# A change to a kernel

A Trainium2 kernel in raw Bass. Each change is traced through the code before it is run; then its result is given, and at the end why.

## The inputs

From the reference program:

~~~python
D_MODEL = 1024
BATCH = 1
SEQ = 1024
DEPTH = 1
DEC_BATCH = 1
DEC_SEQ = 64
PAST_LEN = 512
CHUNK = 64
HEAD_DIM = 64
A_HEADS = 8
A_KV = 2
IDX_HEADS = 4
IDX_DIM = 64
TOPK_MAX = 256
Q_BLOCK = 128
B_HEADS = 8
B_KV = 2
WINDOW = 128
W_CHUNKS = WINDOW // CHUNK
A_WIDTH = A_HEADS * HEAD_DIM
B_WIDTH = B_HEADS * HEAD_DIM
N_BUCKETS = 32
MAX_DISTANCE = 1024
EPS = 1e-6
NEG = -1e30
COL_NAMES = ('a_q', 'a_k', 'a_v', 'a_z', 'i_q', 'i_k', 'i_w', 'b_q', 'b_k', 'b_v', 'b_z', 'g_a', 'g_b')
COL_SIZES = (A_WIDTH, A_KV * HEAD_DIM, A_KV * HEAD_DIM, A_WIDTH, IDX_HEADS * IDX_DIM, IDX_DIM, IDX_HEADS,
             B_WIDTH, B_KV * HEAD_DIM, B_KV * HEAD_DIM, B_WIDTH, D_MODEL, D_MODEL)
IN_WIDTH = sum(COL_SIZES)
kernel_name = 'hybrid_dsa_swa_stream_step'
_drawn_inputs = setup_inputs
def setup_inputs(seed: int = 0) -> dict:
    key = jax.random.key(seed)
    ks = jax.random.split(key, 22)
    f32 = jnp.float32
    def nrm(k, shape, s=1.0):
        return s * jax.random.normal(k, shape, f32)
    wc = min(WINDOW, PAST_LEN)
    return {
        'x_prompt': nrm(ks[0], (BATCH, SEQ, D_MODEL)),
        'x_sample': nrm(ks[1], (DEC_BATCH, DEC_SEQ, D_MODEL)),
        'cache_a_k': nrm(ks[2], (DEPTH, DEC_BATCH, PAST_LEN, A_KV, HEAD_DIM)),
        'cache_a_v': nrm(ks[3], (DEPTH, DEC_BATCH, PAST_LEN, A_KV, HEAD_DIM)),
        'cache_a_ik': nrm(ks[4], (DEPTH, DEC_BATCH, PAST_LEN, IDX_DIM)),
        'cache_b_k': nrm(ks[5], (DEPTH, DEC_BATCH, wc, B_KV, HEAD_DIM)),
        'cache_b_v': nrm(ks[6], (DEPTH, DEC_BATCH, wc, B_KV, HEAD_DIM)),
        'c_prompt': nrm(ks[7], (BATCH, D_MODEL)),
        'c_sample': nrm(ks[8], (DEC_BATCH, D_MODEL)),
        'norm_g': 1.0 + nrm(ks[9], (DEPTH, D_MODEL), 0.05),
        'w_ada': nrm(ks[10], (DEPTH, D_MODEL, 3 * D_MODEL), 0.5 * D_MODEL ** -0.5),
        'b_ada': nrm(ks[11], (DEPTH, 3 * D_MODEL), 0.01),
        'w_in': nrm(ks[12], (DEPTH, D_MODEL, IN_WIDTH), D_MODEL ** -0.5),
        'a_q_norm': 1.0 + nrm(ks[13], (DEPTH, HEAD_DIM), 0.05),
        'a_k_norm': 1.0 + nrm(ks[14], (DEPTH, HEAD_DIM), 0.05),
        'b_q_norm': 1.0 + nrm(ks[15], (DEPTH, HEAD_DIM), 0.05),
        'b_k_norm': 1.0 + nrm(ks[16], (DEPTH, HEAD_DIM), 0.05),
        'b_sinks': nrm(ks[17], (DEPTH, B_HEADS)),
        'rel_bias': nrm(ks[18], (N_BUCKETS, A_HEADS + B_HEADS), 0.5),
        'w_oa': nrm(ks[19], (DEPTH, A_WIDTH, D_MODEL), A_WIDTH ** -0.5),
        'w_ob': nrm(ks[20], (DEPTH, B_WIDTH, D_MODEL), B_WIDTH ** -0.5),
        'w_out': nrm(ks[21], (DEPTH, D_MODEL, D_MODEL), D_MODEL ** -0.5),
    }
def setup_inputs(seed=0):
    import zlib
    import numpy as np
    out = dict(_drawn_inputs(seed))
    spreads = {}
    factors = {'cache_a_k': 5.068,
     'cache_a_v': 3.998,
     'cache_a_ik': 4.492,
     'b_ada': 4.099,
     'a_q_norm': 8.0,
     'b_q_norm': 43.38,
     'b_sinks': 64.0,
     'rel_bias': 6.302}
    for name, (base, spread) in spreads.items():
        noise = np.random.default_rng([zlib.crc32(name.encode()), seed]).standard_normal(out[name].shape)
        drawn = base * np.exp(spread * noise) if base else spread * noise
        out[name] = jnp.asarray(drawn.astype(out[name].dtype))
    for name, factor in factors.items():
        out[name] = (out[name] * factor).astype(out[name].dtype)
    return out
~~~

## The kernel

This version passes the check below. Parts that the changes do not touch are left out, as marked.

~~~python
import concourse.bass as bass
from concourse import mybir
from contextlib import ExitStack
F32 = mybir.dt.float32
F32R = mybir.dt.float32r
BF16 = mybir.dt.bfloat16
I32 = mybir.dt.int32
ALU = mybir.AluOpType
ACT = mybir.ActivationFunctionType
AX = mybir.AxisListType
D = 1024
KD = D // 128
SEQ, DEC, PAST, WIN = 1024, 64, 512, 128
TOK = SEQ + DEC
NT = SEQ // 128 + 1
SAMPLE = NT - 1
HD = 64
CHUNK = 64
IDX_W = 4 * HD + HD + 4
NAT_W = 1536
CW = 512
GROUPS = [(0, 384), (384, 384), (768, 320)]
NEG_BIG = 1e30
TAKEN = -3.0e38
KSEL, KSEL_S = 256, (PAST + DEC) // 4
BIAS_L = 1151
EPS = 1e-6
SBUF0 = 16512
def rows_of(t):
    return DEC if t == SAMPLE else 128
def keys_of(t):
    return PAST + DEC if t == SAMPLE else 128 * (t + 1)
def keys_b(t):
    return WIN + DEC if t == SAMPLE else (128 if t == 0 else 256)
def build_program(nc, t):
    ctx = ExitStack()
    with ctx:
        def at(name, shape, dt, offset):
            return nc.alloc_sbuf_tensor_at(name, shape, dt, offset=SBUF0 + offset)
        def sem(name):
            return ctx.enter_context(nc.semaphore(name))
        PS = ctx.enter_context(nc.psum_tensor("PS", [128, 8, 512], F32))
        def bank(b):
            return PS[:, b, :]
        HH = at("HH", [128, KD, TOK], F32R, 0)
        HL = at("HL", [128, KD, TOK], F32R, 34816)
        WB = 69632
        WH = [at(f"WH{i}", [128, KD, CW], F32R, WB + 32768 * i) for i in range(2)]
        WL = [at(f"WL{i}", [128, KD, CW], F32R, WB + 32768 * i + 16384) for i in range(2)]
        RAW = at("RAW", [128, 4, CW], F32, WB + 65536)
        XB = WB + 65536 + 8192
        XT = at("XT", [128, KD, TOK], F32, XB)
        IQT = at("IQT", [128, 4, TOK], F32R, XB)
        IKT = at("IKT", [128, 2, SEQ], F32R, XB + 17408)
        IKTS = at("IKTS", [128, 2, PAST + DEC], F32R, XB + 25600)
        STG2 = at("STG2", [128, 2, CW], F32, XB + 30208)
        STG = at("STG", [128, 3, CW], F32, XB)
        ZS = at("ZS", [128, 2, 384], F32, XB + 6144)
        ZC = at("ZC", [128, 2, 384], F32, XB + 9216)
        MASK = at("MASK", [128, 5184], BF16, XB + 24448)
        SCB = XB + 34816
        SC = at("SC", [128, 4800], F32, SCB)
        SM = SCB + 19200
        XNAT = [at(f"XN{i}", [128, D], F32, WB + 4096 * i) for i in range(8)] + \
               [at("XN8", [128, D], F32, 61440)]
        WADA = [at(f"WADA{k}", [128, 3 * D], F32, 12288 * k) for k in range(5)] + \
               [at(f"WADA{k}", [128, 3 * D], F32, WB + 32768 + 12288 * (k - 5)) for k in (5, 6)] + \
               [at("WADA7", [128, 3 * D], F32, SCB)]
        ONEH = at("ONEH", [32, BIAS_L], F32, WB + 32768 + 24576)
        BV = at("BV", [16, BIAS_L], F32, SCB + 12288)
        SQJ = at("SQJ", [128, D], F32, 65536)
        MROW = at("MROW", [2, 2 * D], F32, 61440)
        MROWG = at("MROWG", [2, D], F32, WB + 32768 + 24576)
        off = [SM]
        def small(name, shape, dt=F32):
            n = 1
            for s in shape[1:]:
                n *= s
            n *= 2 if dt == BF16 else 4
            h = at(name, shape, dt, off[0])
            off[0] += (n + 31) // 32 * 32
            return h
        IDF = small("IDF", [128, 128])
        IDR = small("IDR", [128, 128], F32R)
        IDB = small("IDB", [128, 128], BF16)
        GAM = small("GAM", [128, 4, HD])
        SINK = small("SINK", [128, 8])
        NSINK = small("NSINK", [128, 8])
        CS = small("CS", [128, KD, 2])
        CG = small("CG", [128, KD, 2])
        CSIL = small("CSIL", [128, KD, 2])
        NG = small("NG", [128, KD])
        BADA = small("BADA", [128, 24])
        RELB = small("RELB", [32, 16])
        MOD = small("MOD", [128, 24, 2])
        SCL = small("SCL", [128, KD, 2])
        SS = small("SS", [128, NT])
        RV = small("RV", [128, NT])
        RI = small("RI", [128, NT], I32)
        RT = small("RT", [128, NT])
        RY = small("RY", [128, NT])
        IW = small("IW", [128, NT, 4])
        GROW = small("GROW", [16, 128])
        M8 = small("M8", [128, 2, 8])
        NM = small("NM", [128, 2, 8])
        DEN = small("DEN", [128, 2, 8])
        ES = small("ES", [128, 2, 8])
        SD = small("SD", [128, 8])
        RDEN = small("RDEN", [128, 8])
        IN2 = [at(f"IN{i}", [128, 6, 2, HD], F32R, off[0] + 3072 * i) for i in range(2)]
        NIDX = at("NIDX", [128, 2, IDX_W], F32, off[0] + 6144)
        CIK = at("CIK", [128, 4, HD], F32, off[0] + 6144 + 2624)
        SSQ = at("SSQ", [128, NT * 20], F32, off[0] + 9792)
        RVQ = at("RVQ", [128, NT * 20], F32, off[0])
        RIQ = at("RIQ", [128, NT * 20], I32, off[0] + 768)
        RTQ = at("RTQ", [128, NT * 20], F32, off[0] + 1536)
        RYQ = at("RYQ", [128, NT * 20], F32, XB + 23552)
        assert SBUF0 + off[0] + 9792 + 720 <= 229344, off[0]
        BTA = at("BTA", [128, 8, 1024], F32, 0)
        BTB = at("BTB", [128, 8, 256], F32, 32768)
        KTA = at("KTA", [128, 2, 2, SEQ], F32R, 40960)
        KTAS = at("KTAS", [128, 2, 2, PAST + DEC], F32R, 57344)
        QKV = at("QKV", [128, 2, NAT_W], F32, WB)
        QS = at("QS", [128, 16, 2, HD], F32R, WB + 12288)
        KS = at("KS", [128, 4, 4, HD], F32R, WB + 20480)
        QT = [at("QT0", [128, 16, 128], F32R, WB + 24576), at("QT1", [128, 16, 128], F32R, WB + 65536)]
        BT0 = at("BT0", [128, 8, 128], F32, WB + 65536)
        VA0 = at("VA0", [128, 128], F32, SCB + 18432)
        KTB = at("KTB", [128, 2, 2, SEQ], F32R, 102400)
        KTBS = at("KTBS", [128, 2, 2, WIN + DEC], F32R, 118784)
        VA = at("VA", [128, 8, 128], F32, 121856)
        VAS = at("VAS", [128, 5, 128], F32, 125952)
        VB = at("VB", [128, 8, 128], F32, 128512)
        VBS = at("VBS", [128, 2, 128], F32, 132608)
        XNB = at("XNB", [128, 20, HD], F32, XB + 6144)
        XG = at("XG", [128, 20, HD], F32, XB + 12288)
        LG = [at("LG0", [128, 1024], F32, XB), at("LG1", [128, 1024], F32, XB + 17408)]
        ATTN = [at("ATTN0", [128, 512], F32, XB + 4096), at("ATTN1", [128, 512], F32, 67584)]
        PB = [at("PB0", [128, 1024], F32, SCB), at("PB1", [128, 1024], F32, SCB + 4096), at("PB2", [128, 1024], F32, off[0] + 4096)]
        ZT = at("ZT", [128, 4, 128], F32, XB + 21504)
        PT = at("PT", [128, 2, 1024], F32, SCB + 8192)
        KSC = at("KSC", [128, 2, 4, HD], F32R, SCB + 16384)
        ATS = at("ATS", [128, 2, 4, 128], F32, off[0])
        CK = at("CK", [128, 5, 128], F32, off[0] + 8192)
        ZH = at("ZH", [128, KD, TOK], F32R, 0)
        ZL = at("ZL", [128, KD, TOK], F32R, 34816)
        MH = at("MH", [128, KD, TOK], F32R, 69632)
        ML = at("ML", [128, KD, TOK], F32R, 104448)
        ZST = [at(f"ZST{g}", [128, KD, GROUPS[g][1]], F32, (WB, WB + 12288, 122880)[g]) for g in range(3)]
        WOH = [at("WOH0", [128, KD, 128], F32R, 135168), at("WOH1", [128, KD, 128], F32R, XB)]
        WOL = [at("WOL0", [128, KD, 128], F32R, 139264), at("WOL1", [128, KD, 128], F32R, XB + 4096)]
        ORAW = at("ORAW", [128, 2, KD, 128], F32, XB + 8192)
        GT = at("GT", [128, 3, 2, 384], F32, XB + 16384)
        TM = at("TM", [128, 2, 3, 384], F32, XB + 25600)
        GATE = at("GATE", [128, 2, D], F32, SCB)
        YW = 256
        NYC = D // YW
        UH = [at("UH0", [128, KD, YW], F32R, SCB + 8192)] + \
             [at(f"UH{i}", [128, KD, YW], F32R, 16384 * (i - 1)) for i in range(1, NYC)]
        UL = [at("UL0", [128, KD, YW], F32R, off[0])] + \
             [at(f"UL{i}", [128, KD, YW], F32R, 16384 * (i - 1) + 8192) for i in range(1, NYC)]
        UQ = [at("UQ0", [128, 2, YW], F32, SCB + 16384), at("UQ1", [128, 2, YW], F32, off[0] + 8192)]
        URAW = [at(f"URAW{i}", [128, KD, YW], F32, XB + 8192 * i) for i in range(2)]
        XR = at("XR", [128, 3, YW], F32, 57344)
        YT = at("YT", [128, 3, YW], F32, 57344 + 3072)
        YO = at("YO", [128, 3, YW], F32, 57344 + 6144)
        snat = nc.dram_tensor("snat", [TOK, NAT_W], F32).ap()
        gz = nc.dram_tensor("gz", [3 * D, TOK], F32).ap()
        attd = nc.dram_tensor("attd", [D, TOK], F32).ap()
        btad = nc.dram_tensor("btad", [128, 8, 1024], F32).ap()
        btbd = nc.dram_tensor("btbd", [128, 8, 256], F32).ap()
        bvd = nc.dram_tensor("bvd", [16, BIAS_L], F32).ap()
        gated = nc.dram_tensor("gated", [2 * KD, 128], F32).ap()
# ... lines 174 to 196 left out
        gated_out = sem("gated_out")
# ... lines 198 to 249 left out
        uq_in = [sem(f"uq_in{i}") for i in range(2)]
# ... lines 251 to 254 left out
        ow_lo = sem("ow_lo")
# ... lines 256 to 259 left out
        m_lo = sem("m_lo")
        gate_in = sem("gate_in")
        uraw_in = [sem(f"uraw_in{i}") for i in range(2)]
        u_hi = sem("u_hi")
        u_lo = sem("u_lo")
# ... lines 265 to 268 left out
        y_out = [sem(f"y_out{i}") for i in range(3)]
        SOFF = {}
        o = 0
        for tt in range(2, NT):
            SOFF[tt] = o
            o += keys_of(tt)
        MOFF = {}
        o = 0
        for tt in range(NT):
            MOFF[tt] = o
            o += keys_of(tt)
        PARTS = [(0, 256), (256, 640), (640, TOK)]
        def tcols(tt):
            return slice(128 * tt, 128 * tt + rows_of(tt))
        CHUNKS = [("idx", 0, IDX_W)]
# ... lines 284 to 286 left out
        NCH = len(CHUNKS)
        PIECES = []
# ... lines 289 to 293 left out
        NP = len(PIECES)
        PEND = [len([1 for c, _, _ in PIECES if c <= e]) for e in range(NCH)]
        ZP = [p for p, (c, j, w) in enumerate(PIECES) if w[0] == "z"]
        NAT0 = 4
        STG_Q = [p - NT for p in range(NP)]
        NST = [len([q for q in STG_Q if q >= 0 and q % 3 == i]) for i in range(3)]
        W_FIRST = 4
        def ibank(i):
            return (0, 1, 4, 5)[i] if i < NAT0 else 0
        def pbank(p):
            return (1, 1, 1, 1, 1, 0, 1, 0, 1)[p] if p < NT else (p - 7) % 4
        ITEMS = NT + PAST // 128
        EARLY_ROUNDS = 8
        SCORED = [tt for tt in range(2, NT)]
        SHEADS = [(tt, h) for tt in SCORED for h in range(4)]
        UNITS = [(tt, br, h) for tt in range(NT) for br in range(2) for h in range(8)]
        NU = len(UNITS)
        OPROJ = [(0, 0), (0, 1), (1, 0), (1, 1), (0, 2), (1, 2)] + [(j, g) for j in range(2, KD) for g in range(3)]
        def unit_keys(u):
            tt, br, _ = UNITS[u]
            return keys_b(tt) if br else keys_of(tt)
        S0, S1 = -23, NU + 9
        TP = {s: [] for s in range(S0, S1)}
# ... lines 317 to 320 left out
        for tt in range(NT):
# ... lines 322 to 330 left out
        TQ = [(s, x) for s in range(S0, S1) for x in TP[s]]
        TIDX = {x: q for q, (_, x) in enumerate(TQ)}
        EARLY_T = 4
        assert all(TQ[n][1] == ("Q", 0, n) for n in range(EARLY_T))
        PREP0 = {16 * (tt - 1): tt for tt in range(NT)}
        CACHE_STEP = {16 * (2 + i): i for i in range(5)}
        LOAD_AT, NORM_AT, SPLIT_AT = -7, -5, 2
        def prep(s, after):
            return PREP0.get(s - after)
        def k_stores(tt):
            return tt + 1 + (tt >= SAMPLE - 1) + (tt >= SAMPLE)
        EV = []
# ... lines 343 to 349 left out
        def evacs(q):
            return EV[:q + 1].count("V"), EV[:q + 1].count("S")
        def wait_evacs(eng, q):
            v, a = evacs(q)
            if v:
                eng.wait_ge(tev_dve, v)
            if a:
                eng.wait_ge(tev_act, a)
        def wait_evac(eng, q):
            eng.wait_ge(tev_dve if EV[q] == "V" else tev_act, evacs(q)[EV[q] == "S"])
        def last_t(u):
            return TIDX[("P", u, (unit_keys(u) + 511) // 512 - 1)]
# ... lines 362 to 399 left out
        def rsqrt_chain(link, out, ss, v, i, tmp, scale):
            link(nc.vector.tensor_scalar(v, ss, scale, EPS, ALU.mult, ALU.add))
            link(nc.vector.tensor_scalar(i, v.bitcast(I32), 1, None, ALU.arith_shift_right))
            link(nc.vector.tensor_scalar(i, i, -1.0, float(0x5F3759DF), ALU.mult, ALU.add))
            for step in range(3):
                y = out if step else i.bitcast(F32)
                link(nc.vector.tensor_tensor(tmp, y, y, ALU.mult))
                link(nc.vector.tensor_tensor(tmp, tmp, v, ALU.mult))
                link(nc.vector.tensor_scalar(tmp, tmp, -0.5, 1.5, ALU.mult, ALU.add))
                link(nc.vector.tensor_tensor(out, y, tmp, ALU.mult))
        w_all_v = t["w_all"].rearrange("(k p) n -> p k n", p=128)
        N_SMALL = 7
        block = ctx.enter_context(nc.Block())
        @block.sync
        def _(sp):
            def raw_load(n):
                c, k = n // KD, n % KD
                if c >= NCH:
                    return
                if n >= 4:
                    sp.wait_ge(lo_done, n - 3)
                _, c0, cw = CHUNKS[c]
                sp.dma_start(RAW[:, n % 4, 0:cw], w_all_v[:, k, c0:c0 + cw]).then_inc(raw_in[n % 4], 16)
            def wada_load(k):
                sp.dma_start(WADA[k][:], t["w_ada"][128 * k:128 * (k + 1), :]).then_inc(wada_in[k], 16)
            def xn_load(tt):
                src = t["x_sample"] if tt == SAMPLE else t["x_prompt"][tcols(tt), :]
                sp.dma_start(XNAT[tt][0:rows_of(tt), :], src).then_inc(x_in[tt], 16)
# ... lines 428 to 521 left out
            def o_load(j):
                if j >= KD:
                    return
                if j >= 2:
                    sp.wait_ge(ow_lo, j - 1)
                sp.dma_start(ORAW[:, j % 2, :, :], wo_v[:, :, 128 * j:128 * (j + 1)]).then_inc(oraw_in[j % 2], 16)
            def z_load(g):
                for i in range(2):
                    sp.wait_ge(att_out[i], 16 * min(3 * (g + 1), NT))
                g0, gn = GROUPS[g]
                sp.dma_start(ZST[g][:], att_v[:, :, g0:g0 + gn]).then_inc(z_in[g], 16)
            def g_load(i):
                j, g = OPROJ[i]
                g0, gn = GROUPS[g]
                for b in range(2):
                    sp.dma_start(GT[:, i % 3, b, 0:gn], gz[D * (1 + b) + 128 * j:D * (1 + b) + 128 * (j + 1), g0:g0 + gn]).then_inc(g_in[i % 3], 16)
            def early_loads():
                sp.wait_ge(qs_lo, NT)
                sp.wait_ge(tr_pe, TIDX[("K", SAMPLE, 1)] + 1)
                sp.wait_ge(k_out, 16 * k_stores(SAMPLE))
                sp.wait_ge(xn4_ready, NT)
                z_load(0)
                z_load(1)
                for j in range(2):
                    o_load(j)
            for s in range(S0, S1):
# ... lines 548 to 555 left out
                if tt is not None and tt >= 2:
                    sp.wait_ge(xg_ready, tt - 1)
                    sp.dma_start(QKV[0:rows_of(tt), tt % 2, :], snat[tcols(tt), :]).then_inc(qkv_in[tt % 2], 16)
                if s % 8 == 0 and 8 <= s < NU + 8:
                    g = s // 8 - 1
                    if g >= 1:
                        wait_evac(sp, TIDX[("A", (g - 1) // 2, (g - 1) % 2)])
                    sp.dma_start(ZT[:, :, 0:rows_of(g // 2)],
                                 gz[512 * (g % 2):512 * (g % 2) + 512, tcols(g // 2)].rearrange("(b p) n -> p b n", p=128)).then_inc(zt_in, 16)
                tt = prep(s, SPLIT_AT)
                if tt is not None:
# ... lines 567 to 583 left out
            for i in range(3 * KD):
# ... lines 585 to 589 left out
                if i == 6:
                    sp.wait_ge(gated_out, 16)
                    for b in range(2):
                        sp.dma_start(GATE[:, b, :], bass.AP(gated.tensor, 128 * b, [[0, 128], [256, KD], [1, 128]])).then_inc(gate_in, 16)
                if g == 2:
                    o_load(j + 2)
                if g == 1 and 2 <= j < 6:
                    q = j - 2
                    if q >= 2:
                        sp.wait_ge(u_lo, 2 * (q - 1))
                    sp.dma_start(UQ[q % 2][:], wout_v[:, 2 * q:2 * q + 2, 0:YW]).then_inc(uq_in[q % 2], 16)
            sp.wait_ge(o_pe, 3 * KD)
            def u_load(c):
                if c >= 3:
                    sp.wait_ge(u_lo, KD * (c - 1))
                sp.dma_start(URAW[c % 2][:], wout_v[:, :, YW * c:YW * (c + 1)]).then_inc(uraw_in[c % 2], 16)
            def x_load(i):
                if i >= NYC * NT:
                    return
                c, tt = i // NT, i % NT
                if i >= 3:
                    sp.wait_ge(y_add, i - 2)
                src = t["x_sample"] if tt == SAMPLE else t["x_prompt"][tcols(tt), :]
                sp.dma_start(XR[0:rows_of(tt), i % 3, :], src[:, YW * c:YW * (c + 1)]).then_inc(xr_in[i % 3], 16)
            for i in range(3):
                x_load(i)
            u_load(1)
            u_load(2)
            for i in range(NYC * NT):
                c, tt = i // NT, i % NT
                if i == NT + 4:
                    u_load(3)
                x_load(i + 3)
                sp.wait_ge(y_add, i + 1)
                dst = t["y_sample"] if tt == SAMPLE else t["y_prompt"][tcols(tt), :]
                sp.dma_start(dst[:, YW * c:YW * (c + 1)], YO[0:rows_of(tt), i % 3, :]).then_inc(y_out[i % 3], 16)
            for i in range(3):
                sp.wait_ge(y_out[i], 16 * NYC * NT // 3)
# ... lines 628 to 631 left out
        def u_low(pool, c):
            for k in range(KD):
                pool.wait_ge(u_hi, KD * c + k + 1)
                nc.gpsimd.tensor_tensor(UL[c][:, k, :], URAW[c % 2][:, k, :], UH[c][:, k, :].bitcast(F32), ALU.subtract).then_inc(u_lo, 1)
        @block.gpsimd
        def _(pool):
            def w_lo(n):
                c, k = n // KD, n % KD
                if c >= NCH:
                    return
                cw = CHUNKS[c][2]
                pool.wait_ge(hi_done, n + 1)
                nc.gpsimd.tensor_tensor(WL[c % 2][:, k, 0:cw], RAW[:, n % 4, 0:cw],
                                        WH[c % 2][:, k, 0:cw].bitcast(F32), ALU.subtract).then_inc(lo_done, 1)
            for n in range(KD):
                w_lo(n)
            pool.wait_ge(mod_pe, 1)
            for n in range(KD, KD + W_FIRST):
                w_lo(n)
            for i in range(ITEMS):
                slot = IN2[i % 2]
                r = rows_of(i) if i < NT else 128
                pool.wait_ge(idx_hi, i + 1)
                if i < NT:
                    nc.gpsimd.tensor_tensor(slot[0:r, 0:4, 1, :], NIDX[0:r, i % 2, 0:256].rearrange("p (h d) -> p h d", h=4),
# ... lines 657 to 668 left out
            for p, (c, j, w) in enumerate(PIECES):
                if c == 1:
                    continue
                if w[0] == "z":
                    z = ZP.index(p)
                    q = STG_Q[p]
                    gn = GROUPS[w[2]][1]
                    pool.wait_ge(piece_ev, p + 1)
                    pool.wait_ge(stg_out[q % 3], 16 * (q // 3))
                    nc.gpsimd.tensor_tensor(STG[:, q % 3, 0:gn], ZS[:, z % 2, 0:gn], ZC[:, z % 2, 0:gn], ALU.mult).then_inc(z_pool, 1)
                if j < KD:
                    w_lo(KD * (c + 1) + j)
            pool.wait_ge(z_pool, len(ZP))
            pool.wait_ge(rms_ready, 1)
            for s in range(S0, S1):
                tt = prep(s, NORM_AT)
                if tt is not None:
                    r = rows_of(tt)
                    q = QKV[0:r, tt % 2, :]
                    pool.wait_ge(qkv_in[tt % 2], 16 * (tt // 2 + 1))
                    for g, (c0, h0, n) in enumerate(((0, 0, 8), (512, 8, 2), (768, 10, 8), (1280, 18, 2))):
                        last = nc.gpsimd.tensor_tensor(
                            XG[0:r, h0:h0 + n, :], q[:, c0:c0 + 64 * n].rearrange("p (h d) -> p h d", h=n),
                            GAM[0:r, g:g + 1, :].broadcast_to([r, n, HD]), ALU.mult)
                    last.then_inc(xg_ready, 1)
                    pool.wait_ge(xg_ready, tt + 1)
                    if tt >= 1:
                        pool.wait_ge(k_out, 16 * k_stores(tt - 1))
                        pool.wait_ge(qs_lo, tt)
                    nc.gpsimd.tensor_tensor(XNB[0:r, :, :], XG[0:r, :, :],
                                            RYQ[0:r, 20 * tt:20 * tt + 20].unsqueeze(2).broadcast_to([r, 20, HD]), ALU.mult).then_inc(xn4_ready, 1)
                tt = prep(s, SPLIT_AT)
                if tt is not None:
                    r = rows_of(tt)
                    pool.wait_ge(qs_hi, tt + 1)
                    for br in range(2):
                        nc.gpsimd.tensor_tensor(QS[0:r, 8 * br:8 * br + 8, 1, :], XNB[0:r, 10 * br:10 * br + 8, :],
# ... lines 706 to 711 left out
                if s in CACHE_STEP:
                    i = CACHE_STEP[s]
                    pool.wait_ge(cache_hi, i + 1)
                    for b in range(2):
                        last = nc.gpsimd.tensor_tensor(KSC[:, :, 2 + b, :], CK[:, i, :].rearrange("p (h d) -> p h d", h=2),
                                                       KSC[:, :, 0, :].bitcast(F32), ALU.subtract)
                    last.then_inc(cache_lo, 1)
            for j in range(2):
                pool.wait_ge(ow_hi, j + 1)
                nc.gpsimd.tensor_tensor(WOL[j % 2][:], ORAW[:, j % 2, :, :], WOH[j % 2][:].bitcast(F32), ALU.subtract).then_inc(ow_lo, 1)
            for i in range(3 * KD):
                j, g = OPROJ[i]
                g0, gn = GROUPS[g]
                pool.wait_ge(m_hi, i + 1)
                nc.gpsimd.tensor_tensor(ML[:, j, g0:g0 + gn], TM[:, i % 2, 2, 0:gn], MH[:, j, g0:g0 + gn].bitcast(F32), ALU.subtract).then_inc(m_lo, 1)
                if g == 2 and j + 2 < KD:
                    pool.wait_ge(ow_hi, j + 3)
                    nc.gpsimd.tensor_tensor(WOL[j % 2][:], ORAW[:, j % 2, :, :], WOH[j % 2][:].bitcast(F32), ALU.subtract).then_inc(ow_lo, 1)
                if g == 1 and 2 <= j < 6:
                    q = j - 2
                    pool.wait_ge(u_hi, 2 * (q + 1))
                    nc.gpsimd.tensor_tensor(UL[0][:, 2 * q:2 * q + 2, :], UQ[q % 2][:], UH[0][:, 2 * q:2 * q + 2, :].bitcast(F32), ALU.subtract).then_inc(u_lo, 2)
            u_low(pool, 1)
            for i in range(NYC * NT):
                c, tt = i // NT, i % NT
                if tt == 4 and c + 2 < NYC:
                    u_low(pool, c + 2)
                r = rows_of(tt)
                pool.wait_ge(y_mul, i + 1)
                pool.wait_ge(xr_in[i % 3], 16 * (i // 3 + 1))
                if i >= 3:
                    pool.wait_ge(y_out[i % 3], 16 * (i // 3))
                nc.gpsimd.tensor_tensor(YO[0:r, i % 3, :], YT[0:r, i % 3, :], XR[0:r, i % 3, :], ALU.add).then_inc(y_add, 1)
        @block.scalar
        def _(act):
            def w_hi(n):
                c, k = n // KD, n % KD
                if c >= NCH:
                    return
                cw = CHUNKS[c][2]
                act.wait_ge(raw_in[n % 4], 16 * (n // 4 + 1))
                if k == 0 and c == 2:
                    act.wait_ge(idx_pe, NT)
                if k == 0 and c >= 3:
                    act.wait_ge(piece_pe, PEND[c - 2])
                nc.scalar.activation(WH[c % 2][:, k, 0:cw], RAW[:, n % 4, 0:cw], ACT.Copy).then_inc(hi_done, 1)
            act.wait_ge(c_in, 16)
            nc.scalar.activation(CG[:], CS[:], ACT.Sigmoid).then_inc(c_sig, 1)
            for q in range(2 * NT):
# ... lines 761 to 763 left out
                nc.scalar.activation(XT[:, 4 * half:4 * half + 4, tcols(tt)],
                                     bank(q % 2).rearrange("p (k n) -> p k n", k=4)[:, :, 0:r], ACT.Copy).then_inc(xt_evac, 1)
            for n in range(KD):
                w_hi(n)
            act.wait_ge(ada_done, 1)
            nc.scalar.copy(MROW[:, D:2 * D], PS[0:2, 4:6, :].rearrange("p b n -> p (b n)")).then_inc(mrow_act, 1)
            def idx_out(i):
                r = rows_of(i)
                act.wait_ge(idx_pe, i + 1)
                if i >= 2:
                    act.wait_ge(ik_out[i % 2], 16 * (i // 2))
                    act.wait_ge(idx_lo, i - 1)
                nc.scalar.activation(NIDX[0:r, i % 2, :], bank(ibank(i))[0:r, 0:IDX_W], ACT.Copy).then_inc(idx_evac, 1)
            for part, (a, b) in enumerate(PARTS):
                if part == 2:
                    idx_out(0)
                for k in range(KD):
                    act.wait_ge(h_ready, KD * part + k + 1)
                    nc.scalar.activation(HH[:, k, a:b], XT[:, k, a:b], ACT.Copy).then_inc(hh_done, 1)
                    if part == 1:
                        w_hi(KD + k)
            def relus(tt):
                for h in range(4):
                    n = SHEADS.index((tt, h))
                    r, nk = rows_of(tt), keys_of(tt)
                    act.wait_ge(score_pe, n + 1)
                    v = PS[0:r, 4 + 2 * (n % 2):6 + 2 * (n % 2), :].rearrange("p b n -> p (b n)")[:, 0:nk]
                    nc.scalar.activation(v, v, ACT.Relu, scale=HD ** -0.5 * 0.5).then_inc(relu_done, 1)
            def nat_evac(c, j, p):
                r = rows_of(j)
                dst = STG2[0:r, p % 2, :] if c == 1 else STG[0:r, STG_Q[p] % 3, :]
                if c == 1 and p >= 2:
                    act.wait_ge(stg2_out[p % 2], 16 * (p // 2))
                nc.scalar.activation(dst, bank(pbank(p))[0:r, :], ACT.Copy).then_inc(nat_copied, 1)
                act.wait_ge(nat_copied, p + 1)
                blocks = [b for b in range(8) if (8 * (c - 1) + b) % 12 < 10]
# ... lines 800 to 837 left out
            def high_parts(tt):
                r = rows_of(tt)
                act.wait_ge(xn4_ready, tt + 1)
                if tt >= 1:
                    act.wait_ge(tr_pe, TIDX[("K", tt - 1, 1)] + 1)
                    act.wait_ge(qs_lo, tt)
                for b in range(2):
                    nc.scalar.activation(QS[0:r, 8 * b:8 * b + 8, 0, :], XNB[0:r, 10 * b:10 * b + 8, :], ACT.Copy)
                    for d in range(2):
                        last = nc.scalar.activation(KS[0:r, 2 * b:2 * b + 2, d, :], XNB[0:r, 10 * b + 8:10 * b + 10, :], ACT.Copy)
                last.then_inc(qs_hi, 1)
            def bias_table(j):
                if j < 4:
                    cols, dst, first = slice(256 * j, 256 * j + 256), btad, 127 + 256 * j
                else:
                    cols, dst, first = slice(0, 256), btbd, 8 * BIAS_L + 895
                act.wait_ge(bvd_out, 16)
                nc.scalar.dma_start(dst[:, :, cols].rearrange("p h j -> h p j"),
                                    bass.AP(bvd.tensor, first, [[BIAS_L, 8], [-1, 128], [1, 256]])).then_inc(bias_out, 16)
# ... lines 857 to 883 left out
            def attention_high(g, half):
                g0, gn = GROUPS[g]
                act.wait_ge(z_in[g], 16)
                ks = slice(4 * half, 4 * half + 4)
                nc.scalar.activation(ZH[:, ks, g0:g0 + gn], ZST[g][:, ks, :], ACT.Copy).then_inc(az_hi, 1)
            for s in range(S0, S1):
                if s == 0:
# ... lines 891 to 906 left out
                if s == NU - 3:
                    act.wait_ge(oraw_in[0], 16)
                    act.wait_ge(qk_pe, NU - 16)
                    nc.scalar.activation(WOH[0][:], ORAW[:, 0, :, :], ACT.Copy).then_inc(ow_hi, 1)
                if s in (NU - 1, NU + 1):
                    act.wait_ge(min_done, NU - 8)
# ... lines 913 to 931 left out
            act.wait_ge(oraw_in[1], 16)
            nc.scalar.activation(WOH[1][:], ORAW[:, 1, :, :], ACT.Copy).then_inc(ow_hi, 1)
            for i in range(3 * KD):
                j, g = OPROJ[i]
                g0, gn = GROUPS[g]
                act.wait_ge(m_dve, i + 1)
                nc.scalar.activation(MH[:, j, g0:g0 + gn], TM[:, i % 2, 2, 0:gn], ACT.Copy).then_inc(m_hi, 1)
                if i == 1:
                    for half in range(2):
                        attention_high(2, half)
                if g == 2 and j + 2 < KD:
                    act.wait_ge(oraw_in[j % 2], 16 * (j // 2 + 2))
                    act.wait_ge(o_pe, i + 1)
                    nc.scalar.activation(WOH[j % 2][:], ORAW[:, j % 2, :, :], ACT.Copy).then_inc(ow_hi, 1)
                if g == 1 and 2 <= j < 6:
                    q = j - 2
                    act.wait_ge(uq_in[q % 2], 16 * (q // 2 + 1))
                    nc.scalar.activation(UH[0][:, 2 * q:2 * q + 2, :], UQ[q % 2][:], ACT.Copy).then_inc(u_hi, 2)
            for c in range(1, NYC):
                act.wait_ge(uraw_in[c % 2], 16 * ((c + 1) // 2))
                for k in range(KD):
                    nc.scalar.activation(UH[c][:, k, :], URAW[c % 2][:, k, :], ACT.Copy).then_inc(u_hi, 1)
        @block.vector
        def _(dve):
            V = nc.vector
            steps = [0]
            def link(ins):
                steps[0] += 1
                ins.then_inc(dve_step, 1)
                dve.wait_ge(dve_step, steps[0])
# ... lines 962 to 995 left out
            def h_low(part, k):
                a, b = PARTS[part]
                dve.wait_ge(hh_done, KD * part + k + 1)
                V.tensor_tensor(HL[:, k, a:b], XT[:, k, a:b], HH[:, k, a:b].bitcast(F32), ALU.subtract).then_inc(hl_done, 1)
            def idx_high(i):
                r = rows_of(i)
                slot = IN2[i % 2]
                if i >= 2:
                    dve.wait_ge(idx_t, i - 1)
                dve.wait_ge(idx_evac, i + 1)
                V.tensor_copy(slot[0:r, 0:4, 0, :], NIDX[0:r, i % 2, 0:256].rearrange("p (h d) -> p h d", h=4))
                V.tensor_copy(IW[0:r, i, :], NIDX[0:r, i % 2, 320:324])
                V.tensor_copy(slot[0:r, 4, :, :], NIDX[0:r, i % 2, 256:320].unsqueeze(1).broadcast_to([r, 2, HD])).then_inc(idx_hi, 1)
# ... lines 1009 to 1057 left out
            def mask(tt):
                r, nk = rows_of(tt), keys_of(tt)
                V.tensor_scalar(MASK[0:r, MOFF[tt]:MOFF[tt] + nk], SC[0:r, SOFF[tt]:SOFF[tt] + nk],
                                -2.0e38, NEG_BIG, ALU.is_gt, ALU.mult).then_inc(mask_done, 1)
# ... lines 1062 to 1084 left out
            def attention_low(q):
                g, ks = q // 2, slice(4 * (q % 2), 4 * (q % 2) + 4)
                g0, gn = GROUPS[g]
                dve.wait_ge(az_hi, q + 1)
                V.tensor_tensor(ZL[:, ks, g0:g0 + gn], ZST[g][:, ks, :], ZH[:, ks, g0:g0 + gn].bitcast(F32), ALU.subtract).then_inc(az_lo, 1)
# ... lines 1090 to 1151 left out
            for i in range(3 * KD):
# ... lines 1153 to 1156 left out
                if i >= 2:
                    dve.wait_ge(m_lo, i - 1)
                V.tensor_tensor(TM[:, i % 2, 0, 0:gn], bank(2 * (i % 2))[:, 0:gn], GT[:, i % 3, 0, 0:gn], ALU.mult)
                link(V.tensor_tensor(TM[:, i % 2, 1, 0:gn], bank(2 * (i % 2) + 1)[:, 0:gn], GT[:, i % 3, 1, 0:gn], ALU.mult))
                V.tensor_tensor(TM[:, i % 2, 2, 0:gn], TM[:, i % 2, 0, 0:gn], TM[:, i % 2, 1, 0:gn], ALU.add).then_inc(m_dve, 1)
                if i == 1:
                    for q in range(4, 6):
                        attention_low(q)
            dve.wait_ge(gate_in, 32)
            for i in range(NYC * NT):
                c, tt = i // NT, i % NT
# ... lines 1168 to 1171 left out
                V.tensor_tensor(YT[0:r, i % 3, :], bank(4 + i % 3)[0:r, 0:YW],
                                GATE[0:r, int(tt == SAMPLE), YW * c:YW * (c + 1)], ALU.mult).then_inc(y_mul, 1)
        @block.tensor
        def _(pe):
            T = nc.tensor
            def three(out, wh, wl, mh, ml, first, last):
                T.matmul(out, wh, mh, start=first, stop=False)
                T.matmul(out, wh, ml, start=False, stop=False)
                return T.matmul(out, wl, mh, start=False, stop=last)
            def ada(k):
                pe.wait_ge(wada_in[k], 16)
                for c in range(6):
                    last = T.matmul(bank(2 + c)[0:2, :], CSIL[:, k, :], WADA[k][:, 512 * c:512 * (c + 1)],
                                    start=(k == 0), stop=(k == KD - 1))
                return last
            def bias_rows(i):
                n = min(512, BIAS_L - 512 * i)
                if i == 2:
                    pe.wait_ge(bias_sb, 1)
                T.matmul(bank(i % 2)[0:16, 0:n], RELB[:], ONEH[:, 512 * i:512 * i + n], start=True, stop=True).then_inc(bias_pe, 1)
            def x_transposes(tt):
                r = rows_of(tt)
                pe.wait_ge(xn_ready, tt + 1)
                for half in range(2):
                    q = 2 * tt + half
                    if q >= 2:
                        pe.wait_ge(xt_evac, q - 1)
                    for b in range(4):
                        k = 4 * half + b
                        last = T.transpose(bank(q % 2)[:, 128 * b:128 * b + r], XNAT[tt][0:r, 128 * k:128 * (k + 1)], IDF[0:r, 0:r])
                    last.then_inc(xt_pe, 1)
# ... lines 1203 to 1232 left out
            def score_head(tt, h):
                r, nk = rows_of(tt), keys_of(tt)
                keys = IKTS if tt == SAMPLE else IKT
                n = SHEADS.index((tt, h))
                if n >= 2:
                    pe.wait_ge(acc_done, n - 1)
                for b in range(0, nk, 512):
                    m = min(512, nk - b)
                    out = PS[0:r, 4 + 2 * (n % 2) + b // 512, 0:m]
                    for part in range(2):
                        last = T.matmul(out, IQT[:, h, tcols(tt)], keys[:, part, b:b + m], start=(part == 0), stop=(part == 1))
                last.then_inc(score_pe, 1)
            def piece(p, quarters=range(4)):
# ... lines 1246 to 1257 left out
                H, L = WH[c % 2], WL[c % 2]
# ... lines 1259 to 1269 left out
            def score(tt, p):
                for h in range(4):
                    if h == 0:
                        if p is not None:
                            piece(p, [0])
                        pe.wait_ge(idx_tev, ITEMS if tt == SAMPLE else tt + 1)
                    score_head(tt, h)
                    if p is not None and h >= 1:
                        piece(p, [h])
            def project(i):
                r = rows_of(i)
                part = [q for q in range(3) if PARTS[q][1] >= 128 * i + r][0]
                pe.wait_ge(hl_done, KD * (part + 1))
                if i >= NAT0:
                    pe.wait_ge(idx_evac, 1 if i == NAT0 else i)
                for k in range(KD):
                    last = three(bank(ibank(i))[0:r, 0:IDX_W], HH[:, k, tcols(i)], HL[:, k, tcols(i)],
                                 WH[0][:, k, 0:IDX_W], WL[0][:, k, 0:IDX_W], k == 0, k == KD - 1)
                last.then_inc(idx_pe, 1)
# ... lines 1289 to 1412 left out
            for i in range(3 * KD):
                j, g = OPROJ[i]
                g0, gn = GROUPS[g]
                if g == 0:
                    pe.wait_ge(ow_lo, j + 1)
                if j == 0:
                    pe.wait_ge(az_lo, 2 * (g + 1))
# ... lines 1420 to 1426 left out
            for i in range(NYC * NT):
                c, tt = i // NT, i % NT
                if c == 0 and tt % 3 == 0:
                    pe.wait_ge(m_lo, 3 * (KD - 1) + tt // 3 + 1)
                if tt == 0:
                    pe.wait_ge(u_lo, KD * (c + 1))
                if i >= 3:
                    pe.wait_ge(y_mul, i - 2)
                for k in range(KD):
                    last = three(bank(4 + i % 3)[0:rows_of(tt), 0:YW], MH[:, k, tcols(tt)], ML[:, k, tcols(tt)],
                                 UH[c][:, k, :], UL[c][:, k, :], k == 0, k == KD - 1)
                last.then_inc(y_pe, 1)
    return nc
_OUTS = [((1, SEQ, D)), ((1, DEC, D)),
         (1, 1, SEQ, 2, HD), (1, 1, SEQ, 2, HD), (1, 1, SEQ, HD), (1, 1, WIN, 2, HD), (1, 1, WIN, 2, HD),
         (1, 1, DEC, 2, HD), (1, 1, DEC, 2, HD), (1, 1, DEC, HD), (1, 1, WIN, 2, HD), (1, 1, WIN, 2, HD)]
_OUT_NAMES = ["y_prompt", "y_sample", "pa_k", "pa_v", "pa_ik", "pb_k", "pb_v", "sa_k", "sa_v", "sa_ik", "sb_k", "sb_v"]
_OUT_SHAPES = [(SEQ, D), (DEC, D), (SEQ, 128), (SEQ, 128), (SEQ, HD), (WIN, 128), (WIN, 128),
               (DEC, 128), (DEC, 128), (DEC, HD), (WIN, 128), (WIN, 128)]
def kernel(**inputs):
# ... lines 1447 to 1453 left out
    def cols(v):
        return np.ascontiguousarray(v.reshape(-1, 128).T)
# ... lines 1456 to 1476 left out
    for name, a in arrays.items():
        a = np.ascontiguousarray(a)
        ins[f"in_{name}"] = a
        t[name] = nc.dram_tensor(f"in_{name}", a.shape, mybir.dt.from_np(a.dtype), kind="ExternalInput").ap()
    for name, shape in zip(_OUT_NAMES, _OUT_SHAPES):
        t[name] = nc.dram_tensor(f"out_{name}", shape, F32, kind="ExternalOutput").ap()
# ... lines 1483 to 1486 left out
~~~

## The check

Each version is built for the chip and then run in the instruction-level simulator with its race detector on. The run must end, and the outputs must be finite and agree with the reference within bounds. A version can fail by a data race, a semaphore race, a deadlock, NaN or inf, wrong values, a read of memory that it has not written, or a refusal by the build. The simulator fills memory that was never written with NaN and refuses most reads of bytes that still belong to an earlier tile.

## Change 1, to the kernel above

~~~diff
--- before.py
+++ after.py
@@ -152,18 +152,18 @@
         ORAW = at("ORAW", [128, 2, KD, 128], F32, XB + 8192)
         GT = at("GT", [128, 3, 2, 384], F32, XB + 16384)
         TM = at("TM", [128, 2, 3, 384], F32, XB + 25600)
-        GATE = at("GATE", [128, 2, D], F32, SCB)
-        YW = 256
+        YW = 512
         NYC = D // YW
-        UH = [at("UH0", [128, KD, YW], F32R, SCB + 8192)] + \
-             [at(f"UH{i}", [128, KD, YW], F32R, 16384 * (i - 1)) for i in range(1, NYC)]
-        UL = [at("UL0", [128, KD, YW], F32R, off[0])] + \
-             [at(f"UL{i}", [128, KD, YW], F32R, 16384 * (i - 1) + 8192) for i in range(1, NYC)]
-        UQ = [at("UQ0", [128, 2, YW], F32, SCB + 16384), at("UQ1", [128, 2, YW], F32, off[0] + 8192)]
-        URAW = [at(f"URAW{i}", [128, KD, YW], F32, XB + 8192 * i) for i in range(2)]
-        XR = at("XR", [128, 3, YW], F32, 57344)
-        YT = at("YT", [128, 3, YW], F32, 57344 + 3072)
-        YO = at("YO", [128, 3, YW], F32, 57344 + 6144)
+        GATE = at("GATE", [128, 2, D], F32, 0)
+        UH = [at("UH0", [128, KD, YW], F32R, SCB), at("UH1", [128, KD, YW], F32R, 8192)]
+        UL0 = [at("UL0", [128, 4, YW], F32R, off[0]), at("UL4", [128, 4, YW], F32R, XB + 8192)]
+        UL1 = at("UL1", [128, KD, YW], F32R, 24576)
+        UL = [[UL0[k // 4][:, k % 4, :] for k in range(KD)], [UL1[:, k, :] for k in range(KD)]]
+        UQ = [at("UQ0", [128, YW], F32, SCB + 16384), at("UQ1", [128, YW], F32, off[0] + 8192)]
+        URAW = at("URAW", [128, KD, YW], F32, XB + 16384)
+        XR = at("XR", [128, 3, YW], F32, 40960)
+        YT = at("YT", [128, 3, YW], F32, 40960 + 6144)
+        YO = at("YO", [128, 3, YW], F32, 40960 + 12288)
         snat = nc.dram_tensor("snat", [TOK, NAT_W], F32).ap()
         gz = nc.dram_tensor("gz", [3 * D, TOK], F32).ap()
         attd = nc.dram_tensor("attd", [D, TOK], F32).ap()
@@ -259,7 +259,7 @@
         m_hi = sem("m_hi")
         m_lo = sem("m_lo")
         gate_in = sem("gate_in")
-        uraw_in = [sem(f"uraw_in{i}") for i in range(2)]
+        uraw_in = sem("uraw_in")
         u_hi = sem("u_hi")
         u_lo = sem("u_lo")
         xr_in = [sem(f"xr_in{i}") for i in range(3)]
@@ -309,6 +309,8 @@
         UNITS = [(tt, br, h) for tt in range(NT) for br in range(2) for h in range(8)]
         NU = len(UNITS)
         OPROJ = [(0, 0), (0, 1), (1, 0), (1, 1), (0, 2), (1, 2)] + [(j, g) for j in range(2, KD) for g in range(3)]
+        UQ_AT = {i: q for q, i in enumerate((8, 10, 12, 14, 18, 19, 20, 21))}
+        YS = NYC * NT
         def unit_keys(u):
             tt, br, _ = UNITS[u]
             return keys_b(tt) if br else keys_of(tt)
@@ -587,52 +589,42 @@
                     sp.wait_ge(m_dve, i - 2)
                 if i >= 1:
                     g_load(i)
-                if i == 6:
-                    sp.wait_ge(gated_out, 16)
-                    for b in range(2):
-                        sp.dma_start(GATE[:, b, :], bass.AP(gated.tensor, 128 * b, [[0, 128], [256, KD], [1, 128]])).then_inc(gate_in, 16)
                 if g == 2:
                     o_load(j + 2)
-                if g == 1 and 2 <= j < 6:
-                    q = j - 2
+                if i in UQ_AT:
+                    q = UQ_AT[i]
                     if q >= 2:
-                        sp.wait_ge(u_lo, 2 * (q - 1))
-                    sp.dma_start(UQ[q % 2][:], wout_v[:, 2 * q:2 * q + 2, 0:YW]).then_inc(uq_in[q % 2], 16)
+                        sp.wait_ge(u_lo, q - 1)
+                    sp.dma_start(UQ[q % 2][:], wout_v[:, q, 0:YW]).then_inc(uq_in[q % 2], 16)
             sp.wait_ge(o_pe, 3 * KD)
-            def u_load(c):
-                if c >= 3:
-                    sp.wait_ge(u_lo, KD * (c - 1))
-                sp.dma_start(URAW[c % 2][:], wout_v[:, :, YW * c:YW * (c + 1)]).then_inc(uraw_in[c % 2], 16)
             def x_load(i):
-                if i >= NYC * NT:
+                if i >= YS:
                     return
                 c, tt = i // NT, i % NT
                 if i >= 3:
                     sp.wait_ge(y_add, i - 2)
                 src = t["x_sample"] if tt == SAMPLE else t["x_prompt"][tcols(tt), :]
                 sp.dma_start(XR[0:rows_of(tt), i % 3, :], src[:, YW * c:YW * (c + 1)]).then_inc(xr_in[i % 3], 16)
+            sp.wait_ge(gated_out, 16)
+            for b in range(2):
+                sp.dma_start(GATE[:, b, :], bass.AP(gated.tensor, 128 * b, [[0, 128], [256, KD], [1, 128]])).then_inc(gate_in, 16)
             for i in range(3):
                 x_load(i)
-            u_load(1)
-            u_load(2)
-            for i in range(NYC * NT):
+            sp.wait_ge(m_lo, 3 * KD)
+            for k in range(0, KD, 4):
+                sp.dma_start(URAW[:, k:k + 4, :], wout_v[:, k:k + 4, YW:2 * YW]).then_inc(uraw_in, 16)
+            for i in range(YS):
                 c, tt = i // NT, i % NT
-                if i == NT + 4:
-                    u_load(3)
                 x_load(i + 3)
                 sp.wait_ge(y_add, i + 1)
                 dst = t["y_sample"] if tt == SAMPLE else t["y_prompt"][tcols(tt), :]
                 sp.dma_start(dst[:, YW * c:YW * (c + 1)], YO[0:rows_of(tt), i % 3, :]).then_inc(y_out[i % 3], 16)
             for i in range(3):
-                sp.wait_ge(y_out[i], 16 * NYC * NT // 3)
+                sp.wait_ge(y_out[i], 16 * YS // 3)
             sp.wait_ge(ik_out[0], 16 * 5)
             sp.wait_ge(ik_out[1], 16 * 4)
             sp.wait_ge(copy_out, 16 * 6)
             sp.wait_ge(k_out, 16 * k_stores(SAMPLE))
-        def u_low(pool, c):
-            for k in range(KD):
-                pool.wait_ge(u_hi, KD * c + k + 1)
-                nc.gpsimd.tensor_tensor(UL[c][:, k, :], URAW[c % 2][:, k, :], UH[c][:, k, :].bitcast(F32), ALU.subtract).then_inc(u_lo, 1)
         @block.gpsimd
         def _(pool):
             def w_lo(n):
@@ -727,21 +719,24 @@
                 if g == 2 and j + 2 < KD:
                     pool.wait_ge(ow_hi, j + 3)
                     nc.gpsimd.tensor_tensor(WOL[j % 2][:], ORAW[:, j % 2, :, :], WOH[j % 2][:].bitcast(F32), ALU.subtract).then_inc(ow_lo, 1)
-                if g == 1 and 2 <= j < 6:
-                    q = j - 2
-                    pool.wait_ge(u_hi, 2 * (q + 1))
-                    nc.gpsimd.tensor_tensor(UL[0][:, 2 * q:2 * q + 2, :], UQ[q % 2][:], UH[0][:, 2 * q:2 * q + 2, :].bitcast(F32), ALU.subtract).then_inc(u_lo, 2)
-            u_low(pool, 1)
-            for i in range(NYC * NT):
+                if i in UQ_AT:
+                    q = UQ_AT[i]
+                    pool.wait_ge(u_hi, q + 1)
+                    if q == 4:
+                        pool.wait_ge(ow_lo, KD)
+                    nc.gpsimd.tensor_tensor(UL[0][q], UQ[q % 2][:], UH[0][:, q, :].bitcast(F32), ALU.subtract).then_inc(u_lo, 1)
+            for i in range(YS):
                 c, tt = i // NT, i % NT
-                if tt == 4 and c + 2 < NYC:
-                    u_low(pool, c + 2)
                 r = rows_of(tt)
                 pool.wait_ge(y_mul, i + 1)
                 pool.wait_ge(xr_in[i % 3], 16 * (i // 3 + 1))
                 if i >= 3:
                     pool.wait_ge(y_out[i % 3], 16 * (i // 3))
                 nc.gpsimd.tensor_tensor(YO[0:r, i % 3, :], YT[0:r, i % 3, :], XR[0:r, i % 3, :], ALU.add).then_inc(y_add, 1)
+                if i < KD // 2:
+                    for k in range(2 * i, 2 * i + 2):
+                        pool.wait_ge(u_hi, KD + k + 1)
+                        nc.gpsimd.tensor_tensor(UL[1][k], URAW[:, k, :], UH[1][:, k, :].bitcast(F32), ALU.subtract).then_inc(u_lo, 1)
         @block.scalar
         def _(act):
             def w_hi(n):
@@ -943,14 +938,13 @@
                     act.wait_ge(oraw_in[j % 2], 16 * (j // 2 + 2))
                     act.wait_ge(o_pe, i + 1)
                     nc.scalar.activation(WOH[j % 2][:], ORAW[:, j % 2, :, :], ACT.Copy).then_inc(ow_hi, 1)
-                if g == 1 and 2 <= j < 6:
-                    q = j - 2
+                if i in UQ_AT:
+                    q = UQ_AT[i]
                     act.wait_ge(uq_in[q % 2], 16 * (q // 2 + 1))
-                    nc.scalar.activation(UH[0][:, 2 * q:2 * q + 2, :], UQ[q % 2][:], ACT.Copy).then_inc(u_hi, 2)
-            for c in range(1, NYC):
-                act.wait_ge(uraw_in[c % 2], 16 * ((c + 1) // 2))
-                for k in range(KD):
-                    nc.scalar.activation(UH[c][:, k, :], URAW[c % 2][:, k, :], ACT.Copy).then_inc(u_hi, 1)
+                    nc.scalar.activation(UH[0][:, q, :], UQ[q % 2][:], ACT.Copy).then_inc(u_hi, 1)
+            for k in range(KD):
+                act.wait_ge(uraw_in, 16 * (k // 4 + 1))
+                nc.scalar.activation(UH[1][:, k, :], URAW[:, k, :], ACT.Copy).then_inc(u_hi, 1)
         @block.vector
         def _(dve):
             V = nc.vector
@@ -1169,7 +1163,7 @@
                 dve.wait_ge(y_pe, i + 1)
                 if i >= 3:
                     dve.wait_ge(y_add, i - 2)
-                V.tensor_tensor(YT[0:r, i % 3, :], bank(4 + i % 3)[0:r, 0:YW],
+                V.tensor_tensor(YT[0:r, i % 3, :], bank(4 + i % 3)[0:r, :],
                                 GATE[0:r, int(tt == SAMPLE), YW * c:YW * (c + 1)], ALU.mult).then_inc(y_mul, 1)
         @block.tensor
         def _(pe):
@@ -1433,8 +1427,8 @@
                 if i >= 3:
                     pe.wait_ge(y_mul, i - 2)
                 for k in range(KD):
-                    last = three(bank(4 + i % 3)[0:rows_of(tt), 0:YW], MH[:, k, tcols(tt)], ML[:, k, tcols(tt)],
-                                 UH[c][:, k, :], UL[c][:, k, :], k == 0, k == KD - 1)
+                    last = three(bank(4 + i % 3)[0:rows_of(tt), :], MH[:, k, tcols(tt)], ML[:, k, tcols(tt)],
+                                 UH[c][:, k, :], UL[c][k], k == 0, k == KD - 1)
                 last.then_inc(y_pe, 1)
     return nc
 _OUTS = [((1, SEQ, D)), ((1, DEC, D)),
~~~

### Trace

1. The hunks in order.
- Layout: `YW` goes from 256 to 512, so `NYC` is 2. `GATE` moves to 0, `UH`, `UL`, `URAW`, `XR`, `YT` and `YO` are resized and moved, and `UQ` changes shape. `UL` becomes a list of lists of access patterns.
- Semaphores: `uraw_in` turns from two semaphores into one.
- Constants: `UQ_AT` maps i = 8, 10, 12, 14, 18, 19, 20, 21 to q = 0..7. `YS` is 18.
- SP: the GATE load moves after `o_pe`. UQ loads take one k each. Two URAW loads replace `u_load(1..3)`. `u_low` is gone.
- Pool: `UL[0][q]` is made per `UQ_AT`, and `UL[1]` is made inside the output loop.
- ACT: `UH[0]` is made per q, and `UH[1]` comes from one URAW.
- DVE and PE: whole banks 4..6 are used, and `UL[c][k]` is read.

2. Space. XB = 69632+65536+8192 = 143360, SCB = 178176 and SM = 197376. The small tiles add up to 4320 bytes, so off[0] = 201696. `UQ1` ends at 16512+201696+8192+2048 = 228448, below 229344. `UL0` has 4*512*4 = 8192 bytes and ends where `UQ1` begins. `UH0` takes SCB to SCB+16384, and `UQ0` follows up to SCB+18432, below SM. These fit.

3. Does `UH0` overwrite live data? It covers `PB0`, `PB1` and `PT`. ACT first writes it at i = 8, after `act.wait_ge(m_dve, 9)`. DVE's ninth product follows PE's output projections, which come after the attention units in PE program order, and the Trainium skill's TensorE page has matmuls complete in program order. `UL0` and the UQ slots occupy the byte ranges the old ones did. Closed by the `m_dve` wait.

4. Does `UL4` (XB+8192 to XB+16384) overwrite live `ORAW`? `ORAW` is 2*8*128*4 = 8192 bytes, exactly this range. Index i = 6+3(j-2)+g, so the last `WOL` subtraction (j+2 = 7) is at i = 17. Pool's q = 4 is at i = 18 and waits `ow_lo` at KD. Increments are 2 before the loop plus 6 in it, 8 in all. ACT's `WOH` reads are covered by the earlier `ow_hi` waits. Closed.

5. UQ rotation. q = 0 and 1 load freely, q = 2 at i = 12 waits `u_lo` 1, q = 4 waits 3, and q = 7 at i = 21 waits 6. Pool reaches `u_lo` 6 at i = 19. SP issued `g_load(21)` before blocking, so items 19 to 21 can advance. ACT waits `uq_in[q % 2]` at 16*(q//2+1); q+2 is issued only after q was consumed, so each target names one transfer. `UQ[q % 2][:]` and `wout_v[:, q, 0:YW]` are both [128, 512]. No cycle and no early reuse.

6. The regions in ZH and ZL. `GATE` takes 0..8192, `UH1` 8192..24576, `UL1` 24576..40960, `XR` 40960..47104, `YT` 47104..53248 and `YO` 53248..59392. All are disjoint and below `MH` at 69632. GATE, XR and URAW loads come after `sp.wait_ge(o_pe, 3 * KD)`, so PE has finished reading ZH and ZL; DVE's reads of ZH fed `az_lo`, on which PE waited. `UH1` and `UL1` follow through `uraw_in` and `u_hi`; `YT` and `YO` follow `y_pe` and `y_mul`. Two GATE loads share `gate_in`, but DVE waits for the full 32, so no partial count is consumed.

7. `URAW` takes XB+16384 to XB+32768, over `GT` (to XB+25600) and most of `TM` (to XB+34816). SP waits `m_lo` 24. ML number 24 is Pool's last read of TM; its `m_hi` and `m_dve` predecessors cover ACT's reads and DVE's reads of GT. The old contents are dead.

8. Now who fills URAW before it is read? The loads are
`sp.dma_start(URAW[:, k:k + 4, :], wout_v[:, k:k + 4, YW:2 * YW]).then_inc(uraw_in, 16)` for k = 0 and 4, with no wait between them. Both are in flight and both raise `uraw_in`. ACT does `act.wait_ge(uraw_in, 16 * (k // 4 + 1))`: for k = 0..3 the target is 16, for k = 4..7 it is 32.

9. Can the target 16 be met by increments of the second load? Per DMA the 16 is one increment from each engine for a [128, ...] transfer, and the Trainium skill's DMA page says completion is not FIFO per issuing engine. It names this very case: with two DMAs in flight on one semaphore, a wait for the first multiple can pass before the first DMA has landed, since the second's engine completions fill the count. For example, 15 increments from the first and 1 from the second make 16 while one engine's partitions of `URAW[:, 0:4, :]` are missing. Is anything else holding ACT back? Before its k = 0 copy ACT only waits for earlier `m_dve` and `uq_in` values. Nothing between the two SP issues separates them. The suspicion stands: the intermediate wait can be met by different increments.

10. The wait of 32 for k = 4..7 is the total and is sound. The removed code had one semaphore per URAW slot, each with at most one load outstanding, so this exposure is new.

11. Progress of the output loop. Pool at i = 0 adds YO, then waits `u_hi` 9 and 10; ACT supplies them from URAW loads issued before SP's output loop. i = 0..3 produce k = 0..7, so `u_lo` reaches 16 and PE's c = 1 start at i = 9 proceeds. To start c = 0, PE needs `m_lo` 22 and `u_lo` 8, both from i = 21. `UL[1][k]` is written before its use under that same count.

12. PSUM and output counts. N = 512 fp32 fills exactly one bank of 2 KiB; banks 4..6 rotate behind `pe.wait_ge(y_mul, i - 2)`. The projection banks read by DVE are 0..3. Each `y_out` slot gets 6 stores, 96 = 16*18//3. Pool touches only SBUF here. These close.

13. Weighing: memory reuse and progress hold at every place traced. The one open fault is `uraw_in`: two unordered DMAs with an intermediate wait at 16. It exists whatever the finishing order in a given run, because the second load is issued with nothing waiting for the first. The read of URAW it guards would also be unordered, but the ambiguous wait is the cause and is met first. The forecast is a semaphore race on `uraw_in`; the remaining doubt is whether the detector treats same-queue loads as ordered.

Verdict before the run: it fails with a semaphore race (chance of passing: 14 in 100).

### Result

The version failed with a semaphore race.

~~~text
SemaphoreRace: Activation (I-3483) waits for semaphore $218 uraw_in >= 16, which can be met by SP (I-844) (incremented it to 16) and also by SP (I-845) (incremented it to 32): on hardware the wait may pass after either.
~~~

## Trying a fix

Step 9 of the trace found this fault. SP (I-844) and SP (I-845) are the two unseparated URAW loads, and Activation (I-3483) is the wait on uraw_in for 16. The repair counts each half's increments separately, so each load gets its own semaphore.

~~~diff
--- before.py
+++ after.py
@@ -260,5 +260,5 @@
         m_lo = sem("m_lo")
         gate_in = sem("gate_in")
-        uraw_in = sem("uraw_in")
+        uraw_in = [sem(f"uraw_in{i}") for i in range(2)]
         u_hi = sem("u_hi")
         u_lo = sem("u_lo")
@@ -613,5 +613,5 @@
             sp.wait_ge(m_lo, 3 * KD)
             for k in range(0, KD, 4):
-                sp.dma_start(URAW[:, k:k + 4, :], wout_v[:, k:k + 4, YW:2 * YW]).then_inc(uraw_in, 16)
+                sp.dma_start(URAW[:, k:k + 4, :], wout_v[:, k:k + 4, YW:2 * YW]).then_inc(uraw_in[k // 4], 16)
             for i in range(YS):
                 c, tt = i // NT, i % NT
@@ -944,5 +944,5 @@
                     nc.scalar.activation(UH[0][:, q, :], UQ[q % 2][:], ACT.Copy).then_inc(u_hi, 1)
             for k in range(KD):
-                act.wait_ge(uraw_in, 16 * (k // 4 + 1))
+                act.wait_ge(uraw_in[k // 4], 16)
                 nc.scalar.activation(UH[1][:, k, :], URAW[:, k, :], ACT.Copy).then_inc(u_hi, 1)
         @block.vector
~~~

Each of the two semaphores now receives one load's 16 increments, so a wait for 16 names that half alone. Both loads stay in flight together. The semaphore count returns to that of the kernel before the change, and no byte moves. The UQ, XR and output rotations keep one transfer outstanding per semaphore, and gate_in is waited for at its full 32. The remaining risk is a memory race that the first message hid in the moved layout, chiefly around left-out lines. Chance of passing: 88 in 100.

The patched version passed the check.

The run confirms that one semaphore per half passes the check and shows no second fault behind the first; the patched version was not run on a chip. The patch cures the fault and adds no order between the loads: both URAW loads stay in flight, and the early start on k = 0..3 remains. The three hunks ran only together. The printed code shows no other place to mend: the two loads on `gate_in` are waited for at their full 32.

## Why change 1 failed

The deciding rule comes from the message and from the Trainium skill's page on DMA: each engine adds its share when its own data lands, so while two DMAs in flight share a semaphore, only their total shows what has landed. Before the change, the third URAW load reused a semaphore only behind `sp.wait_ge(u_lo, KD * (c - 1))`. By that page a chip could take old bytes of `GT`, which lie under `URAW[:, 0:4, :]`, into `UH[1]` in place of the weights; no chip run shows this.

The trace in hindsight. The forecast before the first run was right, and steps 8 to 10 decided it. One sentence of step 9 is false in detail: before its k = 0 copy ACT waits not only for `m_dve` and `uq_in` but also, in the loop just before, for `oraw_in`, `o_pe` and, through `attention_high`, `z_in`. None of these waits separates the two loads, so the conclusion holds. Step 13's doubt, "whether the detector treats same-queue loads as ordered", is settled: for these two loads it does not. Step 3 rests partly on left-out lines, since the attention matmuls and the vector engine's waits before its products are not printed. Step 6 likewise rests on the unprinted increments of `o_pe`. The pass of the patched version, which keeps the new layout and the `UQ_AT` rotation, fits the closings of steps 2 to 7, 11 and 12 in the simulator only.

To carry over. When several DMAs share a semaphore, as where one load is split so that a consumer can start early, check every wait below the total. If the DMAs are in flight together, an intermediate count does not say which load has landed.
